# A change to a kernel

A Trainium2 kernel in Tile. Each change is traced through the code before it is run; then its result is given, and at the end why.

## The inputs

From the reference program:

~~~python
D_MODEL = 1024
BATCH = 1
SEQ = 512
DEPTH = 2
N_Q_HEADS = 8
N_KV_HEADS = 2
Q_PER_KV = N_Q_HEADS // N_KV_HEADS
HEAD_DIM = 64
WINDOW = 128
ATTN_BLOCK = 128
ATTN_Q_WIDTH = N_Q_HEADS * HEAD_DIM
ATTN_KV_WIDTH = N_KV_HEADS * HEAD_DIM
N_RET_HEADS = 8
RET_KEY_DIM = 32
RET_VAL_DIM = 64
RET_CHUNK = 128
RET_QK_WIDTH = N_RET_HEADS * RET_KEY_DIM
RET_V_WIDTH = N_RET_HEADS * RET_VAL_DIM
D_FF_DENSE = 2816
N_EXPERTS = 8
TOP_K = 2
D_FF_EXPERT = 1408
N_DENSE_LAYERS = (DEPTH + 1) // 2
N_MOE_LAYERS = DEPTH // 2
IN_SIZES = (ATTN_Q_WIDTH, ATTN_KV_WIDTH, ATTN_KV_WIDTH,
            RET_QK_WIDTH, RET_QK_WIDTH, RET_V_WIDTH, RET_V_WIDTH, RET_V_WIDTH,
            2 * D_MODEL)
IN_WIDTH = sum(IN_SIZES)
DEEPNORM_ALPHA = (2 * DEPTH) ** 0.25
DEEPNORM_BETA = (8 * DEPTH) ** -0.25
LN_EPS = 1e-5
GN_EPS = 1e-5
NEG_INF = -1e30
kernel_name = 'hybrid_swa_retention_moe_deepnorm'
~~~

The reference program's inputs, by name, type and shape:

~~~text
x: float32 [1, 512, 1024]
ln_emb_g: float32 [1024]
ln_emb_b: float32 [1024]
w_in: float32 [2, 1024, 4864]
b_gate: float32 [2, 2048]
sink_logits: float32 [2, 8]
decay_fwd: float32 [2, 8]
decay_bwd: float32 [2, 8]
w_o_attn: float32 [2, 512, 1024]
w_o_ret: float32 [2, 512, 1024]
w_out: float32 [2, 1024, 1024]
ln1_g: float32 [2, 1024]
ln1_b: float32 [2, 1024]
ffn_w1: float32 [1, 1024, 2816]
ffn_w3: float32 [1, 1024, 2816]
ffn_w2: float32 [1, 2816, 1024]
router_w: float32 [1, 1024, 8]
router_b: float32 [1, 8]
moe_w1: float32 [1, 8, 1024, 1408]
moe_w3: float32 [1, 8, 1024, 1408]
moe_w2: float32 [1, 8, 1408, 1024]
ln2_g: float32 [2, 1024]
ln2_b: float32 [2, 1024]
~~~

## The kernel

This version passes the check below. Parts that the changes do not touch are left out, as marked.

~~~python
import numpy as np
import concourse.bass as bass
import concourse.tile as tile
from concourse import mybir
F32 = mybir.dt.float32
F32R = mybir.dt.float32r
BF = mybir.dt.bfloat16
I32 = mybir.dt.int32
AF = mybir.ActivationFunctionType
OP = mybir.AluOpType
AX = mybir.AxisListType
S, D, DEPTH, T = 512, 1024, 2, 4
KT = D // 128
NE = 8
FE = 1408
NF = FE // 128
IN_ORDER = (0, 1, 2, 5, 6, 7, 8, 9, 10, 3, 4) + tuple(range(11, 19))
FSUB = ((0, 4), (4, 8), (8, 11))
MIX_CHUNKS = 27
FF_CHUNKS = NF + 6
ALPHA = (2 * DEPTH) ** 0.25
EPS = 1e-5
KSCALE = 32 ** -0.5
RAWS = 2
BIG = 1.0e30
POOL_COLS = 1024
ARMS = (0, 128, 256, 384, 448, 512)
def _kpm(w):
    k = w.shape[0] // 128
    return w.reshape(k, 128, w.shape[1]).transpose(1, 0, 2).reshape(128, -1)
def _head_perm():
    idx = []
    for i in range(4):
        idx += list(range(64 * i, 64 * i + 64)) + list(range(64 * (i + 4), 64 * (i + 4) + 64))
    return np.array(idx)
def _ff_chunks(w1, w3, w2):
    out = []
    for f in range(NF):
        c = slice(128 * f, 128 * f + 128)
        a = np.stack([w1[:, c], w3[:, c]], 1).reshape(D, 256)
        out.append(_kpm(a))
    for h in range(2):
        for a, b in FSUB:
            out.append(_kpm(w2[128 * a:128 * b, 512 * h:512 * h + 512]))
    return out
def _mix_chunks(w_in, w_oa, w_or, w_out):
    perm = _head_perm()
    w = np.concatenate([w_in[:, :512][:, perm], w_in[:, 512:]], 1)
    out = [_kpm(w[:, 256 * j:256 * j + 256]) for j in IN_ORDER]
    wo = np.concatenate([w_oa[perm], w_or], 0)
    out += [_kpm(wo[:, 256 * j:256 * j + 256]) for j in range(4)]
    for h in range(2):
        for kh in range(2):
            out.append(_kpm(w_out[512 * kh:512 * kh + 512, 512 * h:512 * h + 512]))
    return out
def chunk_widths():
    mix = [2048] * MIX_CHUNKS
    ff = [2048] * NF + [512 * (b - a) for _ in range(2) for a, b in FSUB]
    return mix + ff * 2 + mix + ff * NE
def pack(inp):
# ... lines 61 to 63 left out
    for h in range(2):
        c = slice(FE * h, FE * h + FE)
        parts += _ff_chunks(g['ffn_w1'][0][:, c], g['ffn_w3'][0][:, c], g['ffn_w2'][0][c])
    parts += _mix_chunks(g['w_in'][1], g['w_o_attn'][1], g['w_o_ret'][1], g['w_out'][1])
    for e in range(NE):
        parts += _ff_chunks(g['moe_w1'][0][e], g['moe_w3'][0][e], g['moe_w2'][0][e])
    wts = np.concatenate([p.ravel() for p in parts])
    lnv = np.stack([g['ln_emb_g'], g['ln_emb_b'],
                    g['ln1_g'][0], g['ln1_b'][0], g['ln2_g'][0], g['ln2_b'][0],
                    g['ln1_g'][1], g['ln1_b'][1], g['ln2_g'][1], g['ln2_b'][1]])
    bg = np.ascontiguousarray(g['b_gate'].reshape(DEPTH, 16, 128).transpose(2, 0, 1)).reshape(128, 32)
    rw = np.ascontiguousarray(_kpm(g['router_w'][0]))
    row = np.concatenate([g['sink_logits'].ravel(),
                          np.stack([g['decay_fwd'], g['decay_bwd']], 1).ravel(),
                          g['router_b'].ravel()])[None, :]
    return {'x': np.ascontiguousarray(g['x'][0]), 'wts': wts, 'lnv': lnv, 'bg': bg, 'rw': rw,
            'row': np.ascontiguousarray(row), 'cst': constants()}
CST = {}
def constants():
    p = np.arange(128)[:, None].astype(np.float64)
    cols, off = [], 0
    def add(name, a):
        nonlocal off
        a = np.asarray(a, np.float32)
        CST[name] = (off, a.shape[1])
        cols.append(a)
        off += a.shape[1]
    add('ident', np.eye(128))
    z = np.zeros((128, 30))
    z[:64, 14] = 1 / 64
    z[64:, 15] = 1 / 64
    add('zone', z)
    sel = np.zeros((128, 16))
    for r in range(16):
        sel[r, r] = 1
        sel[32 + r, r] = 1
    add('sel', sel)
    qs = np.zeros((128, 4))
    for i in range(4):
        qs[:64, i] = 2.0 ** (i + 1)
        qs[64:, i] = 2.0 ** (i + 5)
    add('qs', qs)
    add('misc', np.concatenate([np.full((128, 1), -0.5), np.full((128, 1), EPS), p, 127 - p], 1))
    add('sel4', p // 32 == np.arange(4)[None, :])
    add('iota8', np.tile(np.arange(8.0), (128, 4)))
    add('tri', (p < np.arange(128)[None, :]))
    add('tokid', np.concatenate([np.concatenate([p, p * 0 + 128.0 * t, p * 0 + 1], 1) for t in range(4)], 1))
    add('dump', 512 + p + 128 * np.arange(4)[None, :])
    q = np.arange(128)[:, None]
    kj = np.arange(384)[None, :]
    dist = np.abs(q - kj + 128)
    add('dist', np.where(dist <= 128, -8.0 * dist, -BIG))
    mm = np.arange(128)[None, :]
    add('dF', np.maximum(mm - p, 0))
    add('dB', np.maximum(p - mm, 0))
    add('mF', mm >= p)
    add('mB', p > mm)
    add('pos1', mm + 1 + 0 * p)
    add('posr', 128 - mm + 0 * p)
    add('bd', (p // 32) % 2 == mm // 64)
    add('iota', np.tile(np.arange(512.0) + 1, (128, 1)))
    return np.ascontiguousarray(np.concatenate(cols, 1))
constants()
CW = sum(n for _, n in CST.values())
PERSIST = ('ident', 'zone', 'sel', 'qs', 'misc', 'sel4', 'iota8', 'tri', 'tokid', 'dump')
PW = sum(CST[n][1] for n in PERSIST)
class Kern:
    def __init__(self, tc, args):
        self.tc, self.nc = tc, tc.nc
        self.x, self.wts, self.lnv, self.bg_d, self.rw_d, self.row_d, self.cst_d, self.out = args
        self.widths = chunk_widths()
        self.offs = np.concatenate([[0], np.cumsum([128 * w for w in self.widths])]).tolist()
        self.dma_next = 0
        self.depth = RAWS
        self.moe0 = 2 * MIX_CHUNKS + 2 * FF_CHUNKS
        self.side = []
        self.bank_i = 0
    def alloc(self, p, ps, dr):
        t = lambda n, s, d=F32: p.tile([128] + s, d, name=n)
# ... lines 143 to 151 left out
        self.mv = self.sm[:, 304:312].rearrange("p (t c) -> p t c", t=4)
        self.ve, self.rs = self.sm[:, 312:316], self.sm[:, 316:320]
        self.ps = [ps.tile([128, 512], F32, name=f'ps{i}') for i in range(8)]
        self.xd = dr.tile([S, D], F32, name='xd')
        self.pk = [dr.tile([256, S], F32, name=f'pk{j}') for j in range(4)]
        self.acc = [dr.tile([2 * S, 512], F32, name=f'acc{h}') for h in range(2)]
        a, r = self.A, self.RA
        self.VR = a[:, 0:2048].rearrange("p (t c) -> p t c", t=4)
        self.G = a[:, 2048:6144].rearrange("p (d i s) -> p d i s", d=2, i=4)
        self.GR = a[:, 0:4096].rearrange("p (m s) -> p m s", m=8)
        self.GA = a[:, 6144:10240].rearrange("p (m s) -> p m s", m=8)
        self.X = a[:, 6144:10240].rearrange("p (t c) -> p t c", t=4)
        self.TMP = a[:, 10240:17920]
        self.QP = r[:, 0:4096].rearrange("p (h s) -> p h s", h=8)
        self.KP = r[:, 4096:8192].rearrange("p (h s) -> p h s", h=8)
        self.ATH = r[:, 8192:10240].rearrange("p (i s) -> p i s", i=4)
        self.ATL = r[:, 10240:12288].rearrange("p (i s) -> p i s", i=4)
        self.QT = [r[:, 12288:12800], r[:, 12800:13312]]
        self.HH = r[:, 0:NF * 512].rearrange("p (f s) -> p f s", f=NF)
        self.HL = r[:, NF * 512:2 * NF * 512].rearrange("p (f s) -> p f s", f=NF)
# ... lines 172 to 186 left out
        self.RWP = r[:, 12288:13312].rearrange("p (k m) -> p k m", k=KT)
    def cs(self, name):
        o, n = CST[name]
        return self.cst[:, o:o + n]
    def load_const(self, dst, first, last):
        o = CST[first][0]
        n = CST[last][0] + CST[last][1] - o
        self.nc.sync.dma_start(dst[:, 0:n], self.cst_d[:, o:o + n])
    def raw_of(self, i):
        if i < self.moe0:
            return self.RAW[i % RAWS]
        return self.RAW2[(i - self.moe0) % len(self.RAW2)]
    def w_dma_to(self, n):
        while self.dma_next <= min(n, len(self.widths) - 1):
            i = self.dma_next
            w = self.widths[i]
            src = bass.AP(tensor=self.wts.tensor, offset=self.wts.offset + self.offs[i], ap=[[w, 128], [1, w]])
            if i == 0:
                for a in (0, 1024):
                    self.nc.sync.dma_start(self.raw_of(i)[:, a:a + 1024], src[:, a:a + 1024])
            else:
                self.nc.sync.dma_start(self.raw_of(i)[:, :w], src)
            self.dma_next += 1
    def w_split(self, i, pool=0):
# ... lines 211 to 215 left out
        for a in range(0, w, c):
            b = min(w, a + c)
            self.nc.scalar.copy(h[:, a:b], raw[:, a:b])
            m = max(a, min(b, w - pool))
            if m > a:
                self.nc.vector.tensor_sub(l[:, a:m], raw[:, a:m], h[:, a:m])
            if b > m:
                self.nc.gpsimd.tensor_sub(l[:, m:b], raw[:, m:b], h[:, m:b])
    def w_begin(self, i, pool=0):
        self.w_split(i + 1, pool)
        self.w_dma_to(i + 1 + self.depth)
    def w_view(self, i, k):
        w = self.widths[i]
        return (self.WH[i % 2][:, :w].rearrange("p (k c) -> p k c", k=k),
                self.WL[i % 2][:, :w].rearrange("p (k c) -> p k c", k=k))
    def mm3(self, out, ah, al, bh, bl, first, last):
        mm = self.nc.tensor.matmul
        mm(out, ah, bh, start=first, stop=False)
        mm(out, ah, bl, start=False, stop=False)
        mm(out, al, bh, start=False, stop=last)
    def bank(self, n):
        b = self.ps[self.bank_i % n]
        self.bank_i += 1
        return b
    def pump(self):
        while self.side:
            try:
                next(self.side[0])
                return
            except StopIteration:
                self.side.pop(0)
    def drain_side(self):
        while self.side:
            self.pump()
    def split_out(self, hi, lo, src):
        self.nc.scalar.copy(hi, src)
        self.nc.vector.tensor_sub(lo, src, hi)
    def ln_load(self, i, dst=None):
        dst = self.TMP if dst is None else dst
        self.ln_g, self.ln_b = dst[:, 0:1024], dst[:, 1024:2048]
        for j, o in ((2 * i, self.ln_g), (2 * i + 1, self.ln_b)):
            src = bass.AP(tensor=self.lnv.tensor, offset=self.lnv.offset + j * D, ap=[[0, 128], [1, D]])
            self.nc.sync.dma_start(o, src)
    def ln_stats(self, t, h):
        st = self.sm[:, 16 * t + 6 * h:16 * t + 6 * h + 6]
        self.nc.vector.bn_stats(st, self.X[:, t, 512 * h:512 * h + 512])
    def ln_prep(self, t, n=1):
        nc = self.nc
        for j in range(t, t + n):
            nc.vector.bn_aggr(self.mv[:, j, :], self.sm[:, 16 * j:16 * j + 12])
        nc.gpsimd.tensor_scalar(self.ve[:, t:t + n], self.mv[:, t:t + n, 1], EPS, None, op0=OP.add)
        nc.gpsimd.tensor_tensor(self.rs[:, t:t + n], self.ve[:, t:t + n], self.cs('misc')[:, 0:1].to_broadcast([128, n]), OP.pow)
    def ln_nm(self, t):
        self.nc.vector.scalar_tensor_tensor(self.ve[:, t:t + 1], self.mv[:, t, 0:1], -1.0, self.rs[:, t:t + 1],
                                            op0=OP.mult, op1=OP.mult)
    def ln_main(self, t, how='vv', w=512, nm_done=False):
        nc = self.nc
        mu, rs, nm = self.mv[:, t, 0:1], self.rs[:, t:t + 1], self.ve[:, t:t + 1]
        eng = {'v': nc.vector, 'p': nc.gpsimd}
        if how[0] == 'a' and not nm_done:
            self.ln_nm(t)
        for j, q in enumerate(range(0, D, w)):
            q = slice(q, q + w)
            x = self.X[:, t, q]
            if how[0] == 'a':
                nc.scalar.activation(x, x, AF.Identity, bias=nm, scale=rs)
                nc.vector.tensor_mul(x, x, self.ln_g[:, q])
                eng[how[1:][j % (len(how) - 1)]].tensor_add(x, x, self.ln_b[:, q])
            else:
                nc.vector.scalar_tensor_tensor(x, x, mu, self.ln_g[:, q], op0=OP.subtract, op1=OP.mult)
                nc.vector.scalar_tensor_tensor(x, x, rs, self.ln_b[:, q], op0=OP.mult, op1=OP.add)
    def x_transpose(self, t, banks):
        nc = self.nc
        ident = self.cs('ident')
        for h in range(2):
            b = banks[h]
            for k in range(4):
                nc.tensor.transpose(b[:, 128 * k:128 * k + 128], self.X[:, t, 512 * h + 128 * k:512 * h + 128 * k + 128], ident)
            self.split_out(self.XH[:, 4 * h:4 * h + 4, 128 * t:128 * t + 128],
                           self.XL[:, 4 * h:4 * h + 4, 128 * t:128 * t + 128], b.rearrange("p (k c) -> p k c", k=4))
    def x_spill(self, t):
        self.nc.sync.dma_start(self.xd[128 * t:128 * t + 128, :], self.X[:, t, :])
    def wst(self, i, m, b, tk=slice(0, S), mid=()):
        wh, wl = self.w_view(i, KT)
        c = slice(128 * m, 128 * m + 128)
        for k in range(KT):
            self.mm3(b[:, tk], wh[:, k, c], wl[:, k, c], self.XH[:, k, tk], self.XL[:, k, tk], k == 0, k == KT - 1)
            if k in mid:
                self.pump()
    def proj(self, i, nb, evac, mid=()):
        self.w_begin(i)
        for m in range(2):
            b = self.bank(nb)
            self.wst(i, m, b, mid=mid)
            evac(m, b)
            self.pump()
    def head(self, c0, ev0, ev1):
        bk = [self.ps[4 + j] for j in range(4)]
        lo, hi = slice(0, 256), slice(256, 512)
        for m in range(2):
            self.wst(c0, m, bk[m], lo)
        yield
        self.w_begin(c0)
        yield
        for m in range(2):
            self.wst(c0 + 1, m, bk[2 + m], lo)
        yield
        for n, ev in ((0, ev0), (1, ev1)):
            for m in range(2):
                self.wst(c0 + n, m, bk[2 * n + m], hi)
                if ev is ev0 or ev is ev1:
                    ev(m, bk[2 * n + m])
            if n == 0:
                self.w_begin(c0 + 1)
    def setup(self):
# ... lines 331 to 344 left out
        n = 2 * 8 + 2 * 2 * 8 + 8
        nc.sync.dma_start(self.rowt, bass.AP(tensor=self.row_d.tensor, offset=self.row_d.offset, ap=[[0, 128], [1, n]]))
        self.sink = self.rowt[:, 0:16]
        self.rb = self.rowt[:, 48:56]
# ... lines 349 to 352 left out
    def log_sigmoid(self):
# ... lines 354 to 356 left out
        ab, u, den, z, z2, acc = (w[:, j, :] for j in range(6))
        g = nc.gpsimd
        nc.scalar.activation(ab, d, AF.Abs)
        nc.scalar.activation(u, ab, AF.Exp, scale=-1.0)
# ... lines 361 to 376 left out
        g.tensor_tensor(t, self.lg.rearrange("p (a b) -> p a b", b=4),
                        self.cs('sel4')[:, None, :].to_broadcast([128, 8, 4]), OP.mult)
        g.tensor_add(t[:, :, 0:2], t[:, :, 0:2], t[:, :, 2:4])
        g.tensor_add(self.lgq[:, :, None], t[:, :, 0:1], t[:, :, 1:2])
    def emb(self, head):
        def trans(t, j):
            self.x_transpose(t, self.ps[2 * j:2 * j + 2])
            self.x_spill(t)
# ... lines 385 to 389 left out
        self.ln_nm(1)
        self.ln_main(0, 'avp', nm_done=True)
        self.ln_main(1, 'avp', nm_done=True)
        self.w_split(0, POOL_COLS)
        self.w_dma_to(RAWS)
# ... lines 395 to 402 left out
        self.ln_main(2, 'ap')
        self.ln_main(3, 'av')
        next(head)
        trans(2, 0)
        trans(3, 1)
        for _ in head:
            pass
        self.log_sigmoid()
    def attention(self, l):
        nc = self.nc
        tm = self.TMP
        P = [[tm[:, 1024 + 400 * (2 * s + g):1424 + 400 * (2 * s + g)] for g in range(2)] for s in range(3)]
        PT = [[tm[:, 3424 + 384 * (2 * s + g):3808 + 384 * (2 * s + g)] for g in range(2)] for s in range(2)]
        dist = tm[:, 4960:5344]
        ident = self.cs('ident')
        units = [(i, n) for i in range(4) for n in range(4)]
        sb, tb, obs = self.ps[3:5], self.ps[5:7], (self.ps[2], self.ps[7])
        vt = self.ps[5]
        for t in range(4):
            nc.tensor.transpose(vt[:, 128 * t:128 * t + 128], self.vat[:, 128 * t:128 * t + 128], ident)
        nc.vector.tensor_copy(self.VA.rearrange("p t c -> p (t c)"), vt)
        def keys(n):
            return max(n - 1, 0), min(n + 1, 3)
        def cols(u, g):
            o = 256 + 4 * (2 * (u % 2) + g)
            return (self.sm[:, o + j:o + j + 1] for j in range(4))
        def scores(u):
            i, n = units[u]
            j0, j1 = keys(n)
            w = 128 * (j1 - j0 + 1)
            c0 = 128 * (j0 - n + 1)
            qs, ks = slice(128 * n, 128 * n + 128), slice(128 * j0, 128 * j0 + w)
            for g in range(2):
                h = 4 * g + i
                r = slice(64 * g, 64 * g + 64)
                nc.tensor.matmul(sb[g][:, :w], self.QP[:, h, qs], self.KP[:, g, ks], start=True, stop=False)
                nc.tensor.matmul(sb[g][:, :w], self.QP[r, h, qs], self.KP[r, 2, ks], start=False, stop=True)
            for g in range(2):
                h = 4 * g + i
                p = P[u % 3][g]
                sk = self.sink[:, 8 * l + h:8 * l + h + 1]
                mx, ng, sm, ri = cols(u, g)
                nc.gpsimd.tensor_copy(p[:, 0:1], sk)
                nc.vector.tensor_tensor_reduce(p[:, 1:1 + w], sb[g][:, :w], dist[:, c0:c0 + w],
                                               0.125 * 2.0 ** -(h + 1), sk, OP.add, OP.max, mx)
                nc.vector.tensor_scalar(ng, mx, -1.0, None, op0=OP.mult)
                nc.scalar.activation(p[:, :1 + w], p[:, :1 + w], AF.Exp, bias=ng, accum_out=sm)
        def normalise(u):
            j0, j1 = keys(units[u][1])
            w = 128 * (j1 - j0 + 1)
            for g in range(2):
                mx, ng, sm, ri = cols(u, g)
                nc.vector.reciprocal(ri, sm)
            for g in range(2):
                mx, ng, sm, ri = cols(u, g)
                p = P[u % 3][g]
                nc.vector.tensor_scalar(p[:, 1:1 + w], p[:, 1:1 + w], ri, None, op0=OP.mult)
        def trans(u):
            i, n = units[u]
            j0, j1 = keys(n)
            w = 128 * (j1 - j0 + 1)
            for g in range(2):
                for j in range(j1 - j0 + 1):
                    nc.tensor.transpose(tb[g][:, 128 * j:128 * j + 128], P[u % 3][g][:, 1 + 128 * j:129 + 128 * j], ident)
            nc.scalar.copy(PT[u % 2][0][:, :w], tb[0][:, :w])
            nc.vector.tensor_copy(PT[u % 2][1][:, :w], tb[1][:, :w])
        def av(u):
            i, n = units[u]
            j0, j1 = keys(n)
            ob = obs[i % 2]
            for j in range(j0, j1 + 1):
                for g in range(2):
                    nc.tensor.matmul(ob[64 * g:64 * g + 64, 128 * n:128 * n + 128],
                                     self.VA[:, j, 64 * g:64 * g + 64],
                                     PT[u % 2][g][:, 128 * (j - j0):128 * (j - j0) + 128],
                                     start=(j == j0), stop=(j == j1))
            if n == 3:
                self.split_out(self.ATH[:, i, :], self.ATL[:, i, :], ob)
        U = len(units)
        for s in range(U + 3):
            if 1 <= s <= U:
                normalise(s - 1)
            if s >= 3:
                av(s - 3)
            if 2 <= s <= U + 1:
                trans(s - 2)
            if s < U:
                scores(s)
            yield
    def ret_tiles(self):
        tm = self.TMP
        self.r_cst = tm[:, 0:512].rearrange("p (a d s) -> p a d s", a=2, d=2)
        self.r_tab = tm[:, 512:2560].rearrange("p (h d s) -> p h d s", h=8, d=2)
        self.r_w = [tm[:, 2560 + 1024 * j:3584 + 1024 * j].rearrange("p (c d s) -> p c d s", c=4, d=2) for j in range(2)]
        self.r_k = tm[:, 2560:3584].rearrange("p (m s) -> p m s", m=2)
        self.r_qd = tm[:, 3584:4096].rearrange("p (m d s) -> p m d s", m=2, d=2)
        self.r_c2 = tm[:, 4096:4480]
        self.r_kd = tm[:, 4480:4496].rearrange("p (d h) -> p d h", d=2)
        self.r_gc = tm[:, 4496:4500].rearrange("p (d m) -> p d m", d=2)
        self.r_q = tm[:, 4608:6144].rearrange("p (m d c s) -> p m d c s", m=2, d=2, c=3)
        self.r_st = tm[:, 6144:7680].rearrange("p (d c m s) -> p d c m s", d=2, c=3, m=2)
        self.r_kt = self.A[:, 8192:9728].rearrange("p (d c f) -> p d c f", d=2, c=3)
    def ret_tables(self, l):
        nc = self.nc
        lgq = self.lgq.rearrange("p (l d m) -> p l d m", l=2, d=2)
        for d in range(2):
            pos = self.r_c2[:, 128 * d:128 * d + 128]
            for m in range(2):
                nc.scalar.activation(self.r_qd[:, m, d, :], pos, AF.Exp, scale=lgq[:, l, d, m:m + 1])
        for d in range(2):
            c = 16 * l + 8 * d
            nc.scalar.activation(self.r_kd[:, d, :], self.lg[:, c:c + 8], AF.Exp, scale=self.cs('misc')[:, 3 - d:4 - d])
        nc.scalar.activation(self.r_gc, lgq[:, l], AF.Exp, scale=128.0)
    def ev_qdec(self, m, b):
        for d in range(2):
            x = b[:, 128 - 128 * d:512 - 128 * d].rearrange("p (c s) -> p c s", c=3)
            self.nc.vector.tensor_tensor(self.r_q[:, m, d], x, self.r_qd[:, m, d, None, :].to_broadcast([128, 3, 128]), OP.mult)
    def retention(self, l):
        nc = self.nc
        tm = self.TMP
        sbk, yb, var = self.ps[3:5], self.ps[5:7], self.ps[7]
        zone, ident = self.cs('zone'), self.cs('ident')
        bd = self.r_c2[:, 256:384]
        def scores(h):
            for j in range(4):
                c = slice(128 * j, 128 * j + 128)
                nc.tensor.matmul(sbk[h % 2][:, c], self.KP[:, h, c], self.QP[:, h, c], start=True, stop=True)
            sv = sbk[h % 2].rearrange("p (c s) -> p c s", c=4)
            nc.vector.tensor_tensor(self.r_w[h % 2], sv[:, :, None, :].to_broadcast([128, 4, 2, 128]),
                                    self.r_tab[:, h, None].to_broadcast([128, 4, 2, 128]), OP.mult)
        def av(h):
            g = h % 2
            for j in range(4):
                w = self.r_w[g][:, j].rearrange("p d s -> p (d s)")
                nc.tensor.matmul(yb[j // 2][64 * g:64 * g + 64, 256 * (j % 2):256 * (j % 2) + 256],
                                 self.VR[:, j, 64 * h:64 * h + 64], w, start=j % 2 == 0, stop=False, skip_group_check=True)
        def cross(i):
            r = slice(64 * (i % 2), 64 * (i % 2) + 64)
            for d in range(2):
                for c in range(3):
                    j = c + 1 - d
                    o = 256 * (j % 2) + 128 * d
                    nc.tensor.matmul(yb[j // 2][:, o:o + 128], self.r_st[r, d, c, i // 2, :], self.r_q[r, i // 2, d, c, :],
                                     start=False, stop=True, skip_group_check=True)
        def silu(i):
            sq = tm[:, 512 * i:512 * i + 1024].rearrange("p (d s) -> p d s", d=2)
            for d, eng in ((0, nc.gpsimd), (1, nc.vector)):
                g = self.G[:, d, i, :]
                nc.scalar.activation(sq[:, d, :], g, AF.Sigmoid)
                eng.tensor_tensor(g, g, sq[:, d, :], OP.mult)
        def squares(i):
            sq = tm[:, 512 * i:512 * i + 1024].rearrange("p (d s) -> p d s", d=2)
            for hb in range(2):
                c = slice(256 * hb, 256 * hb + 256)
                y = yb[hb].rearrange("p (c d s) -> p d c s", c=2, d=2)
                nc.scalar.activation(sq[:, :, c].rearrange("p d (c s) -> p d c s", c=2), y, AF.Square)
                g = self.G[:, :, i, c].rearrange("p d (c s) -> p d c s", c=2)
                nc.vector.tensor_tensor(g, g, y, OP.mult)
        def variances(i):
            for d in range(2):
                q = 2 * i + d
                nc.tensor.matmul(var[0:16, :], zone[:, 14 - 2 * q:30 - 2 * q], tm[:, 512 * (i + d):512 * (i + d) + 512],
                                 start=(q == 0), stop=(q == 7))
        def k_trans(m):
            b = self.ps[7 - 2 * m]
            for j in range(4):
                nc.tensor.transpose(b[:, 128 * j:128 * j + 128], self.r_k[:, m, 128 * j:128 * j + 128], ident)
            bv = b.rearrange("p (c h e) -> p c h e", c=4, h=4)
            for d in range(2):
                nc.vector.tensor_tensor(
                    self.r_kt[:, d, :, 128 * m:128 * m + 128].rearrange("p c (h e) -> p c h e", h=4), bv[:, d:d + 3],
                    self.r_kd[:, d, None, 4 * m:4 * m + 4, None].to_broadcast([128, 3, 4, 32]), OP.mult)
        def kv(d, c, b):
            j = c + d
            for i in range(4):
                nc.tensor.matmul(b[64 * (i % 2):64 * (i % 2) + 64, 128 * (i // 2):128 * (i // 2) + 128],
                                 self.r_kt[:, d, c, 64 * i:64 * i + 64], self.VR[:, j, 128 * i:128 * i + 128],
                                 start=True, stop=True)
            nc.vector.tensor_tensor(self.r_st[:, d, c], b.rearrange("p (m s) -> p m s", m=2),
                                    bd[:, None, :].to_broadcast([128, 2, 128]), OP.mult)
        def state(d, c, c0):
            for m in range(2):
                nc.vector.scalar_tensor_tensor(self.r_st[:, d, c, m, :], self.r_st[:, d, c0, m, :], self.r_gc[:, d, m:m + 1],
                                               self.r_st[:, d, c, m, :], op0=OP.mult, op1=OP.add)
        for i in range(4):
            for h in (2 * i, 2 * i + 1):
                for d in range(2):
                    c = 16 * l + 8 * d + h
                    nc.scalar.activation(self.r_tab[:, h, d, :], self.r_cst[:, 0, d, :], AF.Exp, scale=self.lg[:, c:c + 1])
            t = self.r_tab[:, 2 * i:2 * i + 2]
            nc.gpsimd.tensor_tensor(t, t, self.r_cst[:, 1, None].to_broadcast([128, 2, 2, 128]), OP.mult)
            if i % 2:
                yield
        while not self.qk_ready:
            yield
        k_trans(0)
        yield
        k_trans(1)
        yield
        yield
        for c in range(3):
            kv(0, c, sbk[c % 2][:, 0:256])
            kv(1, 2 - c, yb[c % 2][:, 0:256])
            if c:
                state(0, c, c - 1)
                state(1, 2 - c, 3 - c)
            yield
        for s in range(9):
            if s >= 3 and s % 2:
                variances((s - 3) // 2)
            if s < 8:
                scores(s)
            if s >= 1:
                av(s - 1)
                if s % 2 == 0:
                    cross(s // 2 - 1)
                    squares(s // 2 - 1)
                else:
                    silu(s // 2)
            yield
        variances(3)
        v = nc.vector
        v16, vt, rt = tm[0:16, 2560:3072], tm[:, 3072:3136], tm[:, 3136:3200]
        rs = self.QT[0]
        nc.gpsimd.memset(rs[0:64, :].bitcast(F32), 0.0)
        nc.scalar.copy(v16, var[0:16, :])
        yield
        for t in range(4):
            nc.tensor.transpose(var[:, 16 * t:16 * t + 16], v16[:, 128 * t:128 * t + 128], ident[0:16, 0:16])
        v.tensor_scalar(vt, var[:, 0:64], EPS, None, op0=OP.add)
        nc.gpsimd.tensor_tensor(rt, vt, self.cs('misc')[:, 0:1].to_broadcast([128, 64]), OP.pow)
        for _ in range(8):
            yield
        for t in range(4):
            nc.tensor.transpose(var[0:16, 128 * t:128 * t + 128], rt[:, 16 * t:16 * t + 16], ident)
        v.tensor_copy(rs[0:16, :], var[0:16, :])
        v.tensor_sub(rs[32:48, :], var[0:16, :], rs[0:16, :])
        def selector(i):
            o = self.QT[1][0:64, 256 * (i % 2):256 * (i % 2) + 256].rearrange("p (c e) -> p c e", c=4)
            nc.gpsimd.tensor_copy(o, self.cs('sel')[0:64, 4 * i:4 * i + 4, None].to_broadcast([64, 4, 64]))
        selector(0)
        yield
        yield
        bk = [self.ps[5:7], self.ps[3:5]]
        for i in range(5):
            if i < 4:
                if i < 3:
                    selector(i + 1)
                for d in range(2):
                    c = 256 * (i % 2) + 128 * d
                    nc.tensor.matmul(bk[i % 2][d], self.QT[1][0:64, c:c + 128], rs[0:64, :], start=True, stop=True)
            if i >= 1:
                for d in range(2):
                    g = self.G[:, d, i - 1, :]
                    v.tensor_mul(g, g, bk[(i - 1) % 2][d])
                t = self.G[:, 0, i - 1, :]
                nc.gpsimd.tensor_add(t, t, self.G[:, 1, i - 1, :])
                nc.scalar.copy(self.QP[:, 2 * i - 2, :], t)
                nc.gpsimd.tensor_sub(self.KP[:, 2 * i - 2, :], t, self.QP[:, 2 * i - 2, :])
            yield
    def ev_q(self, j):
        nc = self.nc
        qs = self.cs('qs')
        def f(m, b):
            i = 2 * j + m
            for g in range(2):
                a = slice(64 * g, 64 * g + 64)
                z = slice(64 - 64 * g, 128 - 64 * g)
                h = 4 * g + i
                s = qs[a, i:i + 1]
                nc.scalar.activation(self.QP[a, h, :], b[a], AF.Copy, scale=s)
                nc.vector.scalar_tensor_tensor(self.QP[z, h, :], b[a], s, self.QP[a, h, :], op0=OP.mult, op1=OP.subtract)
        return f
    def mixer_head(self, base):
        return self.head(base, self.ev_q(0), self.ev_q(1))
    def mixer(self, l, base, nxt):
        nc = self.nc
        tm = self.TMP
        self.vat = tm[:, 0:512]
        self.VA = tm[:, 512:1024].rearrange("p (t c) -> p t c", t=4)
        self.load_const(tm[:, 4960:5344], 'dist', 'dist')
        cc = base + 2
        def ev_kv(m, b):
            if m == 0:
                for g in range(2):
                    a, z = slice(64 * g, 64 * g + 64), slice(64 - 64 * g, 128 - 64 * g)
                    nc.scalar.copy(self.KP[a, g, :], b[a])
                    nc.scalar.copy(self.KP[z, g, :], b[a])
                    nc.vector.tensor_sub(self.KP[a, 2, :], b[a], self.KP[a, g, :])
            else:
                nc.scalar.copy(self.vat, b)
        self.proj(cc, 3, ev_kv)
        cc += 1
        self.side = [self.attention(l)]
        for j in range(2):
            self.w_begin(cc)
            wh, wl = self.w_view(cc, KT)
            for t in range(4):
                b = self.bank(2)[:, 0:256]
                tk = slice(128 * t, 128 * t + 128)
                for k in range(KT):
                    self.mm3(b, self.XH[:, k, tk], self.XL[:, k, tk], wh[:, k, :], wl[:, k, :], k == 0, k == KT - 1)
                bv = b.rearrange("p (h e) -> p h e", h=4)
                mu = self.sm[:, 272 + 4 * t:276 + 4 * t]
                nc.vector.tensor_reduce(mu, bv, AX.X, OP.add)
                nc.vector.scalar_tensor_tensor(
                    self.VR[:, t, 256 * j:256 * j + 256].rearrange("p (h e) -> p h e", h=4),
                    mu[:, :, None].to_broadcast([128, 4, 64]), -1.0 / 64, bv, op0=OP.mult, op1=OP.add)
                self.pump()
            cc += 1
        for d in range(2):
            for j in range(2):
                def ev_g(m, b, d=d, j=j):
                    nc.vector.tensor_copy(self.G[:, d, 2 * j + m, :], b)
                self.proj(cc, 2, ev_g, mid=(3,))
                cc += 1
        self.drain_side()
        self.ret_tiles()
        self.load_const(self.r_c2, 'pos1', 'bd')
        self.load_const(tm[:, 0:512], 'dF', 'mB')
        self.ret_tables(l)
        self.qk_ready = False
        self.side = [self.retention(l)]
        def ev_qk(dst, rep, scale, pk):
            def f(m, b):
                if dst is self.QP:
                    self.ev_qdec(m, b)
                else:
                    nc.scalar.activation(self.r_k[:, m, :], b, AF.Copy, scale=scale)
                hi, lo = self.QT if m == 0 else (tm[:, 6144:6656].bitcast(F32R), tm[:, 6656:7168].bitcast(F32R))
                nc.scalar.activation(hi, b, AF.Copy, scale=scale)
                nc.vector.scalar_tensor_tensor(lo, b, scale, hi, op0=OP.mult, op1=OP.subtract)
# ... lines 735 to 739 left out
            return f
        self.proj(cc, 3, ev_qk(self.QP, (0, 0, 1, 1), 1.0, self.pk[0:2]))
        self.proj(cc + 1, 3, ev_qk(self.KP, (0, 1, 0, 1), KSCALE, self.pk[2:4]))
        cc += 2
        self.qk_ready = True
        self.pump()
        def ev_gate(dst, gi, j):
            def f(m, b):
                q = 2 * j + m
                c = 16 * l + 8 * gi + q
                nc.scalar.activation(dst[:, q, :], b, AF.Sigmoid, bias=self.bg[:, c:c + 1])
            return f
# ... lines 752 to 759 left out
        for j in range(4):
            self.w_begin(cc)
            wh, wl = self.w_view(cc, KT)
            for m in range(2):
                q = 2 * j + m
                c = slice(128 * m, 128 * m + 128)
                ba, br = self.bank(8), self.bank(8)
                for k in range(4):
                    self.mm3(ba, wh[:, k, c], wl[:, k, c], self.ATH[:, k, :], self.ATL[:, k, :], k == 0, k == 3)
                for k in range(4):
                    self.mm3(br, wh[:, 4 + k, c], wl[:, 4 + k, c], self.QP[:, 2 * k, :], self.KP[:, 2 * k, :], k == 0, k == 3)
                t1 = tm[:, 2048 + 1024 * (q % 2):2560 + 1024 * (q % 2)]
                t2 = tm[:, 2560 + 1024 * (q % 2):3072 + 1024 * (q % 2)]
                nc.vector.tensor_mul(t1, self.GA[:, q, :], ba)
                nc.vector.tensor_mul(t2, self.GR[:, q, :], br)
                nc.gpsimd.tensor_add(t1, t1, t2)
                self.split_out(self.XH[:, q, :], self.XL[:, q, :], t1)
            cc += 1
        for t in range(T):
            nc.sync.dma_start(self.X[:, t, :], self.xd[128 * t:128 * t + 128, :])
        def wo_mm(ch, t, b, kh):
            wh, wl = self.w_view(ch, 4)
            tk = slice(128 * t, 128 * t + 128)
            for k in range(4):
                kk = 4 * kh + k
                self.mm3(b, self.XH[:, kk, tk], self.XL[:, kk, tk], wh[:, k, :], wl[:, k, :],
                         kh == 0 and k == 0, kh == 1 and k == 3)
        self.tok_out([(cc, cc + 1), (cc + 2, cc + 3)], wo_mm, True, nxt, spill=l == 1, last=l == 1)
        assert cc + 4 == base + MIX_CHUNKS
    def tok_out(self, groups, mmf, first, nxt=None, spill=False, last=False):
        nc = self.nc
        def add(t, h, b):
            x = self.X[:, t, 512 * h:512 * h + 512]
            if first:
                nc.vector.scalar_tensor_tensor(x, x, ALPHA, b, op0=OP.mult, op1=OP.add)
            else:
                nc.vector.tensor_add(x, x, b)
            if nxt:
                self.ln_stats(t, h)
        def trans(t, j):
            self.x_transpose(t, self.ps[2 * j:2 * j + 2])
            if spill:
                self.x_spill(t)
        for h, chunks in enumerate(groups):
            bk = self.ps[4 * h:4 * h + 4]
            split = nxt and h == 1
            lead = chunks[:-2] if split else chunks
            for n, ch in enumerate(lead):
                self.w_begin(ch)
                for t in range(T):
                    mmf(ch, t, bk[t], n)
                    if n == len(chunks) - 1:
                        add(t, h, bk[t])
            if not split:
                continue
            n, a, b = len(lead), chunks[-2], chunks[-1]
            self.w_begin(a)
            mmf(a, 0, bk[0], n)
            mmf(b, 0, bk[0], n + 1)
            add(0, 1, bk[0])
            self.ln_prep(0)
            self.ln_main(0)
            mmf(a, 1, bk[1], n)
            mmf(b, 1, bk[1], n + 1)
            trans(0, 0)
            add(1, 1, bk[1])
            self.ln_prep(1)
            self.ln_main(1)
            mmf(a, 2, bk[2], n)
            mmf(a, 3, bk[3], n)
            trans(1, 1)
            self.w_begin(b)
            if last:
                self.w_dma_to(self.moe0 + 4)
            mmf(b, 2, bk[2], n + 1)
            add(2, 1, bk[2])
            self.ln_prep(2)
            mmf(b, 3, bk[3], n + 1)
            next(nxt)
            add(3, 1, bk[3])
            next(nxt)
            self.ln_prep(3)
# ... lines 842 to 850 left out
    def ev_ff(self, f, n=S):
        nc = self.nc
        st = {}
        def ev(m, b):
            if m == 0:
                g = st['g'] = self.FT[f % len(self.FT)][:, :n]
                nc.scalar.activation(g, b[:, :n], AF.Silu)
            else:
                g = st['g']
                nc.vector.tensor_mul(g, g, b[:, :n])
                self.split_out(self.HH[:, f, :n], self.HL[:, f, :n], g)
        return ev
    def zero_dump(self):
        z = self.TMP[:, 4928:5440]
        self.nc.gpsimd.memset(z, 0.0)
        for h in range(2):
            dv = self.acc[h][S:2 * S, :].rearrange("(r p) c -> p r c", p=128)
            self.nc.gpsimd.dma_start(dv, z[:, None, :].to_broadcast([128, 4, 512]))
    def ff_head(self, base):
        self.FT = [self.TMP[:, 2048 + 512 * j:2560 + 512 * j] for j in range(4)]
        return self.head(base, self.ev_ff(0), self.ev_ff(1))
    def ffn(self, base, nxt):
        cc = base
        self.ln_load(2)
        for hh in range(2):
            for f in range(2 if hh == 0 else 0, NF):
                self.proj(cc + f, 8, self.ev_ff(f))
            if hh == 0:
                self.zero_dump()
            cc += NF
            def mmf(ch, t, b, n):
                a, z = FSUB[n]
                wh, wl = self.w_view(ch, z - a)
                tk = slice(128 * t, 128 * t + 128)
                for f in range(a, z):
                    self.mm3(b, self.HH[:, f, tk], self.HL[:, f, tk], wh[:, f - a, :], wl[:, f - a, :],
                             f == 0, f == NF - 1)
            self.tok_out([(cc, cc + 1, cc + 2), (cc + 3, cc + 4, cc + 5)], mmf, hh == 0,
                         nxt if hh else None, spill=hh == 1)
            cc += 6
    def moe_consts(self):
        nc = self.nc
        rw = self.rw.rearrange("p (k e) -> p k e", k=KT)
        nc.vector.memset(self.RWP.rearrange("p k m -> p (k m)").bitcast(F32), 0.0)
        self.split_out(self.RWP[:, :, 0:8], self.RWP[:, :, 8:16], rw)
        nc.gpsimd.memset(self.ONE, 1.0)
        nc.gpsimd.tensor_copy(self.TRI, self.cs('tri'))
        for e in range(NE):
            nc.gpsimd.tensor_copy(self.TID[:, e, :, 0:3], self.cs('tokid').rearrange("p (t c) -> p t c", t=4))
        self.load_const(self.iota, 'iota', 'iota')
# ... lines 901 to 915 left out
            nc.tensor.transpose(self.lgt[:, 16 * t:16 * t + 16], lt[:, 128 * t:128 * t + 128], self.cs('ident')[0:16, 0:16])
    def routing(self):
# ... lines 918 to 936 left out
        AB = self.AB
# ... lines 938 to 972 left out
    def one_hots(self, e, eng):
        for t in range(4):
            eng.tensor_scalar(self.OHS[:, t, :], self.iota, self.rkm[:, t, e:e + 1], None, op0=OP.is_equal)
    def list_mm(self, e, b, c0, c1):
        for c in range(4):
            for t in range(4):
                self.nc.tensor.matmul(b[:, 6 * c + c0:6 * c + c1], self.OHS[:, t, 128 * c:128 * c + 128],
                                      self.TID[:, e, t, c0:c1], start=t == 0, stop=t == 3)
# ... lines 981 to 994 left out
    def list_gate(self, e, b):
        bv = b[:, 0:24].rearrange("p (c w) -> p c w", c=4)
        o = 4 * (e % 2)
        self.nc.vector.tensor_reduce(self.GS[:, o:o + 4], bv[:, :, 3:6], AX.X, OP.add)
    def gather(self, e, c):
        o = 4 * (e % 2) + c
        self.nc.gpsimd.indirect_dma_start(
            out=self.XG[:, c, :], out_offset=None, in_=self.xd[:, :],
            in_offset=bass.IndirectOffsetOnAxis(ap=self.LST[:, o:o + 1], axis=0))
    def gathers(self, e):
        nc, tc = self.nc, self.tc
        pool = mybir.EngineType.Pool
        val = nc.values_load(self.CAT[0:1, e:e + 1], engines=(pool,), min_val=0, max_val=len(ARMS) - 1)
        for k in tc.Switch({pool: val}, len(ARMS)):
            for c in range(1, -(-ARMS[k] // 128)):
                self.gather(e, c)
    def xg_transpose(self, c, banks):
        nc = self.nc
        ident = self.cs('ident')
        for h in range(2):
            b = banks[h]
            for k in range(4):
                o = 512 * h + 128 * k
                nc.tensor.transpose(b[:, 128 * k:128 * k + 128], self.XG[:, c, o:o + 128], ident)
            self.split_out(self.XH[:, 4 * h:4 * h + 4, 128 * c:128 * c + 128],
                           self.XL[:, 4 * h:4 * h + 4, 128 * c:128 * c + 128], b.rearrange("p (k c) -> p k c", k=4))
# ... lines 1021 to 1033 left out
    def next_list(self, e, b):
        if e + 1 < NE:
            self.list_mm(e + 1, b, 0, 6)
            self.list_tok(e + 1, b)
            self.list_gate(e + 1, b)
            self.gather(e + 1, 0)
            self.gathers(e + 1)
# ... lines 1041 to 1121 left out
    def g_transpose(self, a, z):
        nc = self.nc
        j = a // 4
        b = self.ps[3 + j % 2]
        for i in range(z - a):
            nc.tensor.transpose(b[:, 128 * i:128 * i + 128], self.GT[j % 2][:, 128 * i:128 * i + 128], self.cs('ident'))
        bv = b[:, :128 * (z - a)].rearrange("p (i s) -> p i s", i=z - a)
        self.split_out(self.HH[:, a:z, 0:128], self.HL[:, a:z, 0:128], bv)
    def stage1_weights(self, e, cc, n):
        self.bank_i = 0
        self.FT = self.GT
        for f in range(NF):
            self.w_begin(cc + f)
            ev = self.ev_ff(f, n)
            for m in range(2):
                b = self.bank(6)
                self.wst(cc + f, m, b, slice(0, n))
                ev(m, b)
            if f == 3:
                self.next_list(e, self.ps[7])
    def acc_init(self, t0, eng):
        nc = self.nc
        for t in (t0, t0 + 1):
            x = self.X[:, t, :]
            eng.mul(x, x, ALPHA)
            for h in range(2):
                nc.sync.dma_start(self.acc[h][128 * t:128 * t + 128, :], x[:, 512 * h:512 * h + 512])
    def moe(self):
        nc, tc = self.nc, self.tc
        self.depth = len(self.RAW2)
        self.w_dma_to(self.moe0 + self.depth)
        self.acc_init(2, nc.scalar)
        self.routing()
        self.xg_transpose(0, self.ps[0:2])
        self.gathers(0)
        vals = [nc.values_load(self.CAT[0:1, e:e + 1], min_val=0, max_val=len(ARMS) - 1) for e in range(NE)]
        for e in range(NE):
            for k in tc.Switch(vals[e], len(ARMS)):
                self.arm(e, ARMS[k])
    def final_load(self, h):
        for t in range(T):
            self.nc.sync.dma_start(self.XG[:, t, 512 * h:512 * h + 512], self.acc[h][128 * t:128 * t + 128, :])
    def final_stats(self, h):
        for t in range(T):
            self.ln_stats(t, h)
    def final_out(self, add=None):
        nc, v, g = self.nc, self.nc.vector, self.nc.gpsimd
        mv, rs, nm = self.mv, self.rs, self.ve
        a, z = slice(0, 704), slice(704, D)
        def right(t):
            x = self.X[:, t, z]
            nc.scalar.activation(x, x, AF.Identity, bias=nm[:, t:t + 1], scale=rs[:, t:t + 1])
            g.tensor_mul(x, x, self.ln_g[:, z])
            g.tensor_add(x, x, self.ln_b[:, z])
            if t == T - 1:
                nc.scalar.dma_start(self.out[128 * t:128 * t + 128, z], x)
        def left(t):
            x, mu, r = self.X[:, t, a], mv[:, t, 0:1], rs[:, t:t + 1]
            v.scalar_tensor_tensor(x, x, mu, self.ln_g[:, a], op0=OP.subtract, op1=OP.mult)
            v.scalar_tensor_tensor(x, x, r, self.ln_b[:, a], op0=OP.mult, op1=OP.add)
            if t == T - 1:
                nc.sync.dma_start(self.out[128 * t:128 * t + 128, a], x)
            else:
                nc.sync.dma_start(self.out[128 * t:128 * t + 128, :], self.X[:, t, :])
# ... lines 1186 to 1202 left out
    def place_slots(self, nch):
        for c in range(nch):
            self.nc.gpsimd.tensor_scalar(self.XH[:, c, :], self.iota, self.sm[:, 296 + c:297 + c], None, op0=OP.is_equal)
# ... lines 1206 to 1220 left out
        def add(t):
            x = self.X[:, t, 512:1024]
            nc.vector.tensor_add(x, x, bt[t])
        self.final_out(add)
    def body(self):
        self.setup()
        b1 = MIX_CHUNKS
        b2 = b1 + 2 * FF_CHUNKS
        self.emb(self.mixer_head(0))
        self.mixer(0, 0, self.ff_head(b1))
        self.ffn(b1, self.mixer_head(b2))
        self.mixer(1, b2, self.router_wrap())
        self.moe()
    def router_wrap(self):
        r = self.router_head()
        yield from r
def build(tc, args):
    with tc.tile_pool(name='sb', bufs=1) as p, \
            tc.tile_pool(name='ps', bufs=1, space=bass.MemoryType.PSUM) as ps, \
            tc.tile_pool(name='dr', bufs=1, space=bass.MemoryType.DRAM) as dr, \
            tc.manual_schedule():
        k = Kern(tc, args)
        k.alloc(p, ps, dr)
        k.body()
_NAMES = ('x', 'wts', 'lnv', 'bg', 'rw', 'row', 'cst')
def kernel(**inputs):
# ... lines 1247 to 1251 left out
    for name in _NAMES:
        a = packed[name]
        arrays[f"in_{name}_dram"] = a
        args.append(nc.dram_tensor(f"in_{name}_dram", a.shape, mybir.dt.from_np(a.dtype), kind="ExternalInput").ap())
    out = nc.dram_tensor("out_0_dram", (S, D), F32, kind="ExternalOutput").ap()
# ... lines 1257 to 1261 left out
~~~

## The check

Each version is built for the chip and then run in the instruction-level simulator with its race detector on. The run must end, and the outputs must be finite and agree with the reference within bounds. A version can fail by a data race, a semaphore race, a deadlock, NaN or inf, wrong values, a read of memory that it has not written, or a refusal by the build. The simulator fills memory that was never written with NaN and refuses most reads of bytes that still belong to an earlier tile. Tile gives a tile its slot at its first write; tiles of one tag take their slots in the order in which the code first writes them, while other ready work may be reordered; a deadlock over slots is found when the kernel is built. The race detector takes semaphore waits and drains, with what follows from them, as order. Queue order serves between TensorE's matmuls and transposes, except in the row-tile case below; on another engine it does not order a compute instruction's write after an earlier compute instruction's read, whatever the distance. It also counts as data races, when nothing orders them, two engines on one PSUM bank and 32-partition quadrant, reads included; two matmuls from different row tiles of one tiling mode into one bank and quadrant; and two Pool instructions in which different Q7 cores both read or both write the same 16 partitions, the cores being counted from each operand's start partition. A wait on an engine's compute instruction covers its earlier compute instructions. Most reads of SBUF or PSUM bytes last written under another tensor's name are refused, padding included.

## Change 1, to the kernel above

~~~diff
--- before.py
+++ after.py
@@ -95,8 +95,9 @@
     add('zone', z)
     sel = np.zeros((128, 16))
     for r in range(16):
-        sel[r, r] = 1
-        sel[32 + r, r] = 1
+        i, d, half = r // 4, r // 2 % 2, r % 2
+        sel[8 * d + 2 * i + half, r] = 1
+        sel[32 + 8 * d + 2 * i + half, r] = 1
     add('sel', sel)
     qs = np.zeros((128, 4))
     for i in range(4):
@@ -434,9 +435,8 @@
             qs, ks = slice(128 * n, 128 * n + 128), slice(128 * j0, 128 * j0 + w)
             for g in range(2):
                 h = 4 * g + i
-                r = slice(64 * g, 64 * g + 64)
                 nc.tensor.matmul(sb[g][:, :w], self.QP[:, h, qs], self.KP[:, g, ks], start=True, stop=False)
-                nc.tensor.matmul(sb[g][:, :w], self.QP[r, h, qs], self.KP[r, 2, ks], start=False, stop=True)
+                nc.tensor.matmul(sb[g][:, :w], self.QP[:, h, qs], self.KP[:, 2 + g, ks], start=False, stop=True)
             for g in range(2):
                 h = 4 * g + i
                 p = P[u % 3][g]
@@ -530,12 +530,13 @@
             sv = sbk[h % 2].rearrange("p (c s) -> p c s", c=4)
             nc.vector.tensor_tensor(self.r_w[h % 2], sv[:, :, None, :].to_broadcast([128, 4, 2, 128]),
                                     self.r_tab[:, h, None].to_broadcast([128, 4, 2, 128]), OP.mult)
-        def av(h):
-            g = h % 2
+        def av(i):
             for j in range(4):
-                w = self.r_w[g][:, j].rearrange("p d s -> p (d s)")
-                nc.tensor.matmul(yb[j // 2][64 * g:64 * g + 64, 256 * (j % 2):256 * (j % 2) + 256],
-                                 self.VR[:, j, 64 * h:64 * h + 64], w, start=j % 2 == 0, stop=False, skip_group_check=True)
+                for g in range(2):
+                    h = 2 * i + g
+                    w = self.r_w[g][:, j].rearrange("p d s -> p (d s)")
+                    nc.tensor.matmul(yb[j // 2][64 * g:64 * g + 64, 256 * (j % 2):256 * (j % 2) + 256],
+                                     self.VR[:, j, 64 * h:64 * h + 64], w, start=j % 2 == 0, stop=False, skip_group_check=True)
         def cross(i):
             r = slice(64 * (i % 2), 64 * (i % 2) + 64)
             for d in range(2):
@@ -560,9 +561,8 @@
                 nc.vector.tensor_tensor(g, g, y, OP.mult)
         def variances(i):
             for d in range(2):
-                q = 2 * i + d
-                nc.tensor.matmul(var[0:16, :], zone[:, 14 - 2 * q:30 - 2 * q], tm[:, 512 * (i + d):512 * (i + d) + 512],
-                                 start=(q == 0), stop=(q == 7))
+                nc.tensor.matmul(var[32 * d:32 * d + 8, :], zone[:, 14 - 2 * i:22 - 2 * i], tm[:, 512 * (i + d):512 * (i + d) + 512],
+                                 start=(i == 0), stop=(i == 3))
         def k_trans(m):
             b = self.ps[7 - 2 * m]
             for j in range(4):
@@ -607,28 +607,31 @@
                 state(0, c, c - 1)
                 state(1, 2 - c, 3 - c)
             yield
-        for s in range(9):
-            if s >= 3 and s % 2:
-                variances((s - 3) // 2)
-            if s < 8:
-                scores(s)
-            if s >= 1:
-                av(s - 1)
-                if s % 2 == 0:
-                    cross(s // 2 - 1)
-                    squares(s // 2 - 1)
-                else:
-                    silu(s // 2)
+        for i in range(4):
+            scores(2 * i)
+            scores(2 * i + 1)
+            if i:
+                variances(i - 1)
+            silu(i)
             yield
+            av(i)
+            cross(i)
+            squares(i)
+            yield
+        yield
         variances(3)
         v = nc.vector
-        v16, vt, rt = tm[0:16, 2560:3072], tm[:, 3072:3136], tm[:, 3136:3200]
+        v16, vt, rt = tm[:, 2560:3072], tm[:, 3072:3136], tm[:, 3136:3200]
         rs = self.QT[0]
-        nc.gpsimd.memset(rs[0:64, :].bitcast(F32), 0.0)
-        nc.scalar.copy(v16, var[0:16, :])
+        nc.gpsimd.memset(rs.bitcast(F32), 0.0)
+        for d in range(2):
+            r = slice(32 * d, 32 * d + 8)
+            nc.scalar.copy(v16[r, :], var[r, :])
         yield
-        for t in range(4):
-            nc.tensor.transpose(var[:, 16 * t:16 * t + 16], v16[:, 128 * t:128 * t + 128], ident[0:16, 0:16])
+        for d in range(2):
+            r = slice(32 * d, 32 * d + 8)
+            for t in range(4):
+                nc.tensor.transpose(var[:, 16 * t + 8 * d:16 * t + 8 * d + 8], v16[r, 128 * t:128 * t + 128], ident[r, r])
         v.tensor_scalar(vt, var[:, 0:64], EPS, None, op0=OP.add)
         nc.gpsimd.tensor_tensor(rt, vt, self.cs('misc')[:, 0:1].to_broadcast([128, 64]), OP.pow)
         for _ in range(8):
@@ -638,8 +641,8 @@
         v.tensor_copy(rs[0:16, :], var[0:16, :])
         v.tensor_sub(rs[32:48, :], var[0:16, :], rs[0:16, :])
         def selector(i):
-            o = self.QT[1][0:64, 256 * (i % 2):256 * (i % 2) + 256].rearrange("p (c e) -> p c e", c=4)
-            nc.gpsimd.tensor_copy(o, self.cs('sel')[0:64, 4 * i:4 * i + 4, None].to_broadcast([64, 4, 64]))
+            o = self.QT[1][:, 256 * (i % 2):256 * (i % 2) + 256].rearrange("p (c e) -> p c e", c=4)
+            nc.gpsimd.tensor_copy(o, self.cs('sel')[:, 4 * i:4 * i + 4, None].to_broadcast([128, 4, 64]))
         selector(0)
         yield
         yield
@@ -650,7 +653,7 @@
                     selector(i + 1)
                 for d in range(2):
                     c = 256 * (i % 2) + 128 * d
-                    nc.tensor.matmul(bk[i % 2][d], self.QT[1][0:64, c:c + 128], rs[0:64, :], start=True, stop=True)
+                    nc.tensor.matmul(bk[i % 2][d], self.QT[1][:, c:c + 128], rs, start=True, stop=True)
             if i >= 1:
                 for d in range(2):
                     g = self.G[:, d, i - 1, :]
@@ -688,7 +691,8 @@
                     a, z = slice(64 * g, 64 * g + 64), slice(64 - 64 * g, 128 - 64 * g)
                     nc.scalar.copy(self.KP[a, g, :], b[a])
                     nc.scalar.copy(self.KP[z, g, :], b[a])
-                    nc.vector.tensor_sub(self.KP[a, 2, :], b[a], self.KP[a, g, :])
+                    nc.vector.tensor_sub(self.KP[a, 2 + g, :], b[a], self.KP[a, g, :])
+                    nc.vector.tensor_sub(self.KP[z, 2 + g, :], b[a], self.KP[a, g, :])
             else:
                 nc.scalar.copy(self.vat, b)
         self.proj(cc, 3, ev_kv)
~~~

### Trace

1. The hunks, in diff order.
 - `constants`: `sel` gets rows `8d+2i+half` and 32 more, for column `r`.
 - attention `scores`: the second matmul goes from 64 rows and `KP[r,2]` to 128 rows and `KP[:,2+g]`, banks `sb[g]`.
 - retention `av(h)` becomes `av(i)`, j outer and g inner, banks `yb`.
 - `variances`: output `var[32d:32d+8]` of ps[7], zone slice 8 wide.
 - The nine-trip loop becomes four trips of two yields plus one yield.
 - `v16` and `rs` cover 128 partitions; two scalar copies; eight transposes from `v16[r]` with `ident[r, r]`, r = 0:8 or 32:40.
 - `selector` and its matmul use 128 rows.
 - `ev_kv`: writes `KP[a,2+g]` and `KP[z,2+g]`.

2. `sel` against `variances`. Column r=4i+2d+half. For i=0 the zone slice is 14:22, so columns 14 and 15 land on output rows 0 and 1. For i=3 it is 8:16, and they land on rows 6 and 7. Thus `var[32d+2i+half]` holds the value. The first transposes put row 32d+k at column 16t+8d+k, and the later transposes of `rt[:, 16t:16t+16]` give row 8d+2i+half. That is the row of `sel`; the copy 32 rows lower meets `rs[32:48]`, the low part. For r=13 (i=3, d=0, half=1) the row is 7 on both sides. The values agree.

3. Attention operands. For g=0, `ev_q` puts q-high in `QP[0:64,h]` and q-low in `QP[64:128,h]`. `KP[:,0]` holds k-high twice. The new `KP[0:64,2]` and `KP[64:128,2]` are both `b[0:64] - KP[0:64,0]`, which is k-low. For g=1, rows 64:128 and then 0:64 of slot 3 are written. All 128 rows of slots 2 and 3 are written before `scores` reads them. The product gains the q-low·k-low term, a refinement. The new `tensor_sub` has one PSUM input and one SBUF input at the same start partition, with the output 64 partitions away, so the two-SBUF-input quadrant hazard does not arise.

4. Does slot 3 hold something live? It is `r[:,5632:6144]`, the first 512 columns of `HL`. The ffn matmuls that read `HL` precede mixer 1 in program order, and Tile tracks that write-after-read. The attention use ends before `ev_qk` refills `KP`, as for slots 0 to 2.

5. The new loop: does `silu(i)` destroy a table still needed? It writes tm[512i:512i+1024]; `r_tab[h]` sits at 512+256h. Trip i=0 covers h=0,1; i=2 covers tm[1024:2048], h=2..5; i=3 covers tm[1536:2560], h=4..7. Each covered h is at most 2i+1, and `scores(2i+1)` is issued before `silu(i)`. `variances(i-1)` reads tm[512(i-1):512(i+1)] and is issued before `silu(i)` overwrites the upper half. Both `r_w` buffers are written by the two `scores` calls and read by `av(i)` before the next pair.

6. `yb` accumulation in `av(i)`. For j=0, g=0 starts quadrants 0 and 1 of yb[0], and g=1 starts quadrants 2 and 3. j=1 has start False on columns 256:512 whose bits are clear, so it overwrites; j=2 starts yb[1]. `cross(i)` adds with 64-row operands at 64*(i%2). All of one trip's cross matmuls use one row tile, and `squares(i)` must read both banks before `av(i+1)` can write, so cross(0) and cross(1) are separated by waits.

7. `variances` groups: d=0 starts in quadrant 0 and d=1 in quadrant 1 of ps[7], both at i=0. The Trainium skill's PSUM page makes `first_mm` clear only the bank over the quadrants written, so the two open groups do not disturb each other. All 128 rows contract in both, so the row tile is the same and only the column tile differs, which may share a bank.

8. The scalar copies: `v16[0:8]` from `var[0:8]` and `v16[32:40]` from `var[32:40]`, starts 0 and 32. Rows never written in `v16` are not read, since the transposes take only `v16[r]`. The group stopped at i=3 first.

9. The eight transposes, in issue order:
 `nc.tensor.transpose(var[:, 16 * t + 8 * d:16 * t + 8 * d + 8], v16[r, ...], ident[r, r])`.
 d=0: t=0..3, input partitions 0:8, output all 128 partitions, columns 0:8, 16:24, 32:40, 48:56. d=1: t=0..3, input partitions 32:40, output all 128 partitions, columns 8:16, 24:32, 40:48, 56:64. `ident[32:40, 32:40]` is an identity, so the values are right. The operands contract over 8 rows starting at partition 0 or 32. The TensorEngine page of the Trainium skill takes the row position from where the operands start in SBUF: row tiles 0 and 32, both 32 rows by 128 columns, thus one tiling mode.

10. Does anything order the d=0 writes before the d=1 writes? Both sets go to ps[7], quadrants 0 to 3. Between (d=0,t=3) and (d=1,t=0) stands no instruction of any engine that reads `var`; `tensor_scalar(vt, var[:, 0:64], ...)` comes after all eight. The d=1 transposes do depend on the second scalar copy, but that copy waits on `variances`, not on the d=0 transposes. It may finish before they run. Tile leaves a pair of TensorE instructions to queue order, and queue order does not serve across row tiles of one tiling mode. Disjoint columns do not help: the PSUM page states that two TensorE writes from different row tiles of one tiling mode into one bank and quadrant raise the collision error. The removed line used `v16[0:16]` and `ident[0:16, 0:16]`, a single row tile. The suspicion stands.

11. The remaining places. `rs` is zeroed on all 128 partitions by `memset`, then rows 0:16 and 32:48 are written. `selector` copies 128 rows of the persistent `sel`, whose other rows are zero. The matmul contracts 128 finite rows, at row position 0. The later transposes of `rt` contract 128 rows, another mode, and come after the vector read of `var`.

12. Weighing. Indices, values and initialisation close. One fault remains: back-to-back transposes from row tiles 0 and 32 into ps[7] across all quadrants, with nothing that orders them, on every schedule and in both layers. The small doubt is whether an 8-row operand at partition 0 counts as the same tiling mode as the one at 32; their sizes are identical. The forecast is a data race, a PSUM conflict in the retention part of mixer 0.

Verdict before the run: it fails with a data race (chance of passing: 7 in 100).

### Result

The version failed with a data race.

~~~text
PsumBankConflict: PSUM bank conflict (core 0): PE WRITE(ps7_84) and the earlier PE WRITE(ps7_84) both use PSUM bank 7, partitions 0-31, and nothing orders them: the earlier instruction is PE instruction #1241 and engine PE is only synchronized with PE instructions through #1228. PSUM collision: two Tensor Engine matmuls from different row tiles (stationary operands at SBUF partitions 0 and 32, tiling mode 32x128) write the same PSUM bank quadrant (partitions 0-127 and 0-127) without ordering. The PE array runs different row tiles of one tiling mode concurrently; on trn2 this is NRT error 1004 (PSUM_COLLISION) at 4 or more fp32 columns per matmul and silently wrong sums at 1-2 columns.
Prior Instruction I-1934 :  PE Matmult out=[dt.float32@ps7_84_set+48:[[512, 128], [1, 8]]] in=[dt.float32@cst_65_set:[[362, 8], [1, 8]], dt.float32@fa_75_set+13184:[[17920, 8], [1, 128]]] start_tensor_calc=True stop_tensor_calc=True is_transpose=True tile_size=(32, 128) tile_position=(0, 0) 
Current Instruction I-1935 :  PE Matmult out=[dt.float32@ps7_84_set+8:[[512, 128], [1, 8]]] in=[dt.float32@cst_65_set+11616:[[362, 8], [1, 8]], dt.float32@fa_75_set+586240:[[17920, 8], [1, 128]]] start_tensor_calc=True stop_tensor_calc=True is_transpose=True tile_size=(32, 128) tile_position=(32, 0) 
~~~

## Trying a fix

Step 10 found this fault. I-1934 is the transpose of d=0, t=3 (row tile 0, columns 48:56) and I-1935 that of d=1, t=0 (row tile 32, columns 8:16), both in ps7. A repair can supply one row tile, an ordering or different PSUM banks.

~~~diff
--- before.py
+++ after.py
@@ -629,9 +629,8 @@
             nc.scalar.copy(v16[r, :], var[r, :])
         yield
-        for d in range(2):
-            r = slice(32 * d, 32 * d + 8)
-            for t in range(4):
-                nc.tensor.transpose(var[:, 16 * t + 8 * d:16 * t + 8 * d + 8], v16[r, 128 * t:128 * t + 128], ident[r, r])
-        v.tensor_scalar(vt, var[:, 0:64], EPS, None, op0=OP.add)
+        for t in range(4):
+            nc.tensor.transpose(var[:, 64 * t:64 * t + 64], v16[0:64, 128 * t:128 * t + 128], ident[0:64, 0:64])
+        v.tensor_scalar(vt.rearrange("p (t d k) -> p t d k", t=4, d=2),
+                        var[:, 0:256].rearrange("p (t d k) -> p t d k", t=4, d=2)[:, :, :, 0:8], EPS, None, op0=OP.add)
         nc.gpsimd.tensor_tensor(rt, vt, self.cs('misc')[:, 0:1].to_broadcast([128, 64]), OP.pow)
         for _ in range(8):
~~~

Four transposes now take 64 rows from partition 0, so one row tile writes ps7, in queue order. Their 256 columns fit the bank. The vector view picks columns 64t+32d+k and keeps 16t+8d+k in vt. Rows 8:32 and 40:64 of v16 hold finite r_w[0] values of the same tensor, and their outputs are skipped. The main risks are the four-dimensional view and a fault hidden in the later, unexecuted part. Chance of passing: 88 in 100.

The patched version passed the check.

The run confirms the single-row-tile form and the four-dimensional view within the simulator; the patched version was not run on a chip. The patch cures the fault: four transposes from partition 0 are left, which queue order serves. It gives up the 8-row transposes for 64-row ones, 48 of whose rows are stale and whose results are skipped. The change's other hunks stay, and none was tested alone.

## Why change 1 failed

The deciding rule is in the Trainium skill's PSUM page: TensorE writes from different row tiles of one mode into one bank and quadrant can collide when nothing orders them, at disjoint columns too. Queue order does not prevent it.

Before the change, `v16[0:16]` with `ident[0:16, 0:16]` kept all these transposes in one row tile. A chip would be harmed too: each transpose of the failing version writes 8 fp32 columns, and that page measures error 1004 at 4 or more per matmul.

The trace in hindsight. Steps 9 and 10 decided it, and both hold. The doubt in step 12, whether both 8-row operands run in one tiling mode, is settled: the message prints `tile_size=(32, 128)` for both. The patched version passed with the `sel`, attention, `av` and `variances` edits in place. Step 4 rested in part on left-out lines: the refill of `KP` by `ev_qk` is likely in lines 735 to 739, and further views of the same memory may be in lines 172 to 186.

To carry over. When a change splits a TensorE operand by partition start (here 0:16 into 0:8 and 32:40), work out the row tile of each instruction and check that unordered writes from different row tiles of one mode go to different PSUM banks or quadrants, even when their columns are disjoint.
